# A change to a kernel

A Trainium2 kernel in raw Bass. Each change is traced through the code before it is run; then its result is given, and at the end why.

## The inputs

From the reference program:

~~~python
D_MODEL = 1024
BATCH = 1
SEQ = 256
DEPTH = 2
CHUNK = 64
N_MIXERS = 2
MLSTM_HEADS = 4
MLSTM_DK = 128
MLSTM_DV = 256
CONV_W = 4
POOL_WINDOWS = (2, 4, 8, 16)
POOL_GROUPS = 4
POOL_GW = D_MODEL // POOL_GROUPS
MEM_LEN = 256
XATTN_HEADS = 4
XATTN_HD = D_MODEL // XATTN_HEADS
D_FF = 4 * D_MODEL
N_A = (DEPTH + 1) // 2
N_B = DEPTH // 2
ALPHA = (2 * DEPTH) ** 0.25
BETA = (8 * DEPTH) ** -0.25
LN_EPS = 1e-5
DEPTH_2 = 1
N_DIFF_HEADS = 4
DIFF_HEAD_DIM = 64
DIFF_WIDTH = N_DIFF_HEADS * 2 * DIFF_HEAD_DIM
N_MLA_HEADS = 4
MLA_NOPE_DIM = 128
MLA_ROPE_DIM = 64
MLA_QK_DIM = MLA_NOPE_DIM + MLA_ROPE_DIM
MLA_V_DIM = 128
MLA_Q_RANK = 384
MLA_KV_RANK = 256
MLA_WIDTH = N_MLA_HEADS * MLA_V_DIM
MIX_WIDTH = DIFF_WIDTH + MLA_WIDTH
IN_WIDTH = 3 * DIFF_WIDTH + MLA_Q_RANK + MLA_KV_RANK + MLA_ROPE_DIM
IN_SPLITS = [DIFF_WIDTH, 2 * DIFF_WIDTH, 3 * DIFF_WIDTH,
             3 * DIFF_WIDTH + MLA_Q_RANK, 3 * DIFF_WIDTH + MLA_Q_RANK + MLA_KV_RANK]
N_MOD = 6
EPS = 1e-6
def setup_inputs(seed=0):
    out = dict(first_inputs(seed))
    for name, value in second_inputs(seed + 1).items():
        if name != "x":
            out[name + "_2"] = value
    return out
def setup_inputs(seed=0):
    import zlib
    import numpy as np
    out = dict(_drawn_inputs(seed))
    spreads = {}
    factors = {'mlstm_norm_g': 8.0,
     'pool_scale': 8.0,
     'mlp_b1': 6.071,
     'mlp_b2': 3.276,
     'lambda_q1_2': 3.104,
     'g_q_lat_2': 4.933}
    for name, (base, spread) in spreads.items():
        noise = np.random.default_rng([zlib.crc32(name.encode()), seed]).standard_normal(out[name].shape)
        drawn = base * np.exp(spread * noise) if base else spread * noise
        out[name] = __import__('jax').numpy.asarray(drawn.astype(out[name].dtype))
    for name, factor in factors.items():
        out[name] = (out[name] * factor).astype(out[name].dtype)
    return out
~~~

## The kernel

This version passes the check below. Parts that the changes do not touch are left out, as marked.

~~~python
import math
from contextlib import ExitStack
import numpy as np
import concourse.bass as bass
from concourse import mybir
F32 = mybir.dt.float32
F32R = mybir.dt.float32r
ACT = mybir.ActivationFunctionType
ALU = mybir.AluOpType
AX = mybir.AxisListType.X
ALPHA = 4 ** 0.25
LN_EPS = 1e-5
# ... lines 13 to 15 left out
NS = 4
# ... lines 17 to 24 left out
    def add(self, key):
        self.n += 1
        assert self.at.setdefault(key, self.n) == self.n, key
        return self.sem
# ... lines 29 to 34 left out
    def add(self):
        self.n += 1
        return self.sem
# ... lines 38 to 40 left out
    def then_inc(self, sem, by=1):
        return self
# ... lines 43 to 48 left out
    def add(name, src, a, b):
        out.append((name, src, a, b))
# ... lines 51 to 113 left out
def on_act(s, t, h):
    return h == 1 and (s == "mix" or t == 0)
# ... lines 116 to 123 left out
def build_program(nc, I, out):
    ctx = ExitStack()
    with ctx:
# ... lines 127 to 135 left out
        WH = [sb(f"wh{i}", [128, CH], F32R) for i in range(NS)]
        WL = [sb(f"wl{i}", [128, CH], F32R) for i in range(NS)]
        X = sb("X", [128, 2, 1024])
        U = sb("U", [128, 2, 1024])
        S = sb("S", [128, 8, 256])
        XS = sb("XS", [128, 8, 512], F32R)
        XH, XL = XS[:, :, 0:256], XS[:, :, 256:512]
# ... lines 143 to 150 left out
        FH = [FHT[:, 512 * i:512 * i + 512] for i in range(2)]
        FL = [FLT[:, 512 * i:512 * i + 512] for i in range(2)]
# ... lines 153 to 179 left out
        YH, YL = (w[:, 0:1024].rearrange("p (k c) -> p k c", k=4) for w in (FHT, FLT))
# ... lines 181 to 230 left out
        JX = {"mix": [KV[:, 0:1024], KV[:, 1024:2048]]}
# ... lines 232 to 242 left out
        LAT_H, LAT_L = {1: LAT[:, 0:1792], 2: KHL[:, 2048:3968]}, {1: LAT[:, 2048:3840], 2: LAT[:, 4096:6016]}
# ... lines 244 to 254 left out
        w_hi, w_lo, w_hi0, w_lo0, w_ada, w_pool, w_gated, w_lat_hi, w_lat_lo = (
            count(n) for n in "w_hi w_lo w_hi0 w_lo0 w_ada w_pool w_gated w_lat_hi w_lat_lo".split())
        pe_turn, pe_front, pe_mlstm, pe_rows, pe_xa, pe_mlp, pe_pool, pe_mix, pe_ffn = (
            count("pe_" + n) for n in "turn front mlstm rows xa mlp pool mix ffn".split())
        act_front, act_mlstm, act_y, act_ln, act_xa, act_mlp, act_pool, act_mix, act_ffn = (
            count("act_" + n) for n in "front mlstm y ln xa mlp pool mix ffn".split())
        dve_zero, dve_front, dve_mlstm, dve_y, dve_ln, dve_xa, dve_mlp, dve_mod, dve_mix, dve_ffn = (
            count("dve_" + n) for n in "zero front mlstm y ln xa mlp mod mix ffn".split())
        po_front, po_mlstm, po_ln, po_mix = (count("po_" + n) for n in "front mlstm ln mix".split())
        act_own, dve_own, po_own = (sem(n + "_own") for n in ("act", "dve", "po"))
        def tensor(e):
# ... lines 266 to 274 left out
            def fm(m, a, b, off, o, xh=XH, xl=XL, hi=None, lo=None):
                H, L = WH[m % NS], WL[m % NS]
                at = lambda k: slice(k * b + off, k * b + off + 128)
                e.wait_ge(*w_hi[m])
                for k in range(a):
                    if hi:
                        hi(k)
                    e.matmul(o, H[:, at(k)], xh[:, k, :], start=k == 0, stop=False)
# ... lines 283 to 285 left out
                for k in range(a):
                    if lo:
                        lo(k)
                    f = e.matmul(o, H[:, at(k)], xl[:, k, :], start=False, stop=k == a - 1)
                return f
            def wide(m, key, fs=(0, 1), joined=True):
                H, L = WH[m % NS], WL[m % NS]
                at = lambda k, f: slice(256 * k + 128 * f, 256 * k + 128 * f + 128)
                def high(f):
                    W = bank(key + (f,))
                    e.wait_ge(*w_hi[m])
                    for k in range(8):
                        e.matmul(W[:, :], H[:, at(k, f)], XS[:, k, :], start=k == 0, stop=False)
# ... lines 299 to 311 left out
            def tm(m, a, b, c0, c1, o, t, k0, start, stop, xh=XH, xl=XL, hi=None, lo=None, pick=None, amid=None,
# ... lines 313 to 315 left out
                H, L = WH[m % NS], WL[m % NS]
                e.wait_ge(*w_hi[m])
                for k in range(a):
                    if hi:
                        hi(k)
                    e.matmul(o, xh[:, k0 + k, tk], pick(H, k), start=start and k == 0, stop=False)
# ... lines 322 to 329 left out
                def low_x():
                    for k in range(a):
                        if lo:
                            lo(k)
                        f = e.matmul(o, xl[:, k0 + k, tk], pick(H, k), start=False,
# ... lines 335 to 339 left out
            def rows(stage, j, names, xs, first, last, free=None, amid=None, ts=(0, 1), stops=((512, 1024),) * 2,
                     opens=False, closes=False, late=False):
                ms = [M[n] for n in names]
                for t in ts:
# ... lines 344 to 346 left out
                    for i, (nb, n) in enumerate(order):
# ... lines 348 to 357 left out
                        f = tm(m, 2, 1024, c0, c1, o[:, 0:c1 - c0], t, k0,
                               n == 0 and (first or nb > 0 and opens), n == len(ms) - 1 and (last or nb > 0 and closes),
# ... lines 360 to 373 left out
            def pair(s, names, cnt, free):
# ... lines 375 to 388 left out
                for t in range(2):
# ... lines 390 to 398 left out
                    for n in range(2):
                        p = part(n, t, WH, XL, ln_lo(s, t), stop=True)
                        if t == 0:
                            ln_turn(s, 1, n)
                        elif n == 0:
                            p.then_inc(cnt.add(("first",) + names[0]))
                    p.then_inc(cnt.add(("pair",) + names[t]))
                ends[ms[0]] = cnt[("first",) + names[0]]
# ... lines 407 to 431 left out
            def first():
                Ws = [YB[f][:, 0:256] for f in range(2)]
                for q in range(4):
                    ks = range(2 * q, 2 * q + 2)
                    e.wait_ge(*act_front["x", q])
                    e.wait_ge(*(dve_front["w", q] if q < 3 else w_hi[0]))
                    blocks(Ws, 0, WH, XH, ks, start=True)
                    gs = range(0 if q == 1 else 2 * q, 2 * q + 2)
                    if q > 0:
                        e.wait_ge(*act_front["gates"])
                        gate(GH, XH, gs, start=True)
                    e.wait_ge(*(w_lo0[q] if q < 3 else w_lo[0]))
                    blocks(Ws, 0, WL, XH, ks)
                    if q > 0:
                        e.wait_ge(*dve_front["gates"])
                        gate(GL, XH, gs)
                    if q > 0:
                        e.wait_ge(*dve_front["x", q - 1])
                        blocks(Ws, 0, WH, XL, range(2 * q - 2, 2 * q))
                        gate(GH, XL, range(2 * q - 2, 2 * q))
                e.wait_ge(*dve_front["x", 3])
                gate(GH, XL, range(6, 8), stop=True).then_inc(pe_front.add("gates"))
                return blocks(Ws, 0, WH, XL, range(6, 8), stop=True)
# ... lines 455 to 463 left out
            for n in range(15):
                p = e.matmul(WB[3][:, 0:256], XL[:, 7, 0:128], XL[:, 7, :], start=True, stop=True)
            p.then_inc(pe_front.add("zeros"))
            for j in range(4):
                m = M["in", j]
                if j < 2:
                    p = (first, second)[j]()
# ... lines 471 to 547 left out
            def y(j):
                return ((YH, YL, 2 * j) if j < 2 else (XH, XL, 2 * j)) + (
# ... lines 550 to 557 left out
            def by_row(s):
                return s not in ("mix", "ffn")
# ... lines 560 to 584 left out
            def xattn(i, s, after):
# ... lines 586 to 596 left out
                def scores(h):
# ... lines 598 to 600 left out
                    H, L = halves(FH[h % 2]), halves(FL[h % 2])
                    for t in range(2):
                        o, tk = W[:, 256 * t:256 * t + 256], slice(128 * t, 128 * t + 128)
                        for f in range(2):
                            e.matmul(o, H[:, f, tk], KH[:, 2 * h + f, :], start=f == 0, stop=False)
                        for f in range(2):
                            e.matmul(o, H[:, f, tk], KL_[:, 2 * h + f, :], start=False, stop=False)
# ... lines 608 to 620 left out
                def values(h):
# ... lines 622 to 628 left out
                    def product(d, v, x, m, start=False, stop=False):
                        c = 256 * (h % 2) + 128 * d
                        return e.matmul(W[:, 256 * d:256 * d + 256], v[:, m, h // 2, c:c + 128],
                                        x[:, 256 * m:256 * m + 256], start=start, stop=stop)
                    for d in range(2):
                        for m in range(2):
                            product(d, VMH, PTH, m, start=m == 0)
                        for m in range(2):
                            product(d, VML, PTH, m)
                        e.wait_ge(*dve_xa["pt", i, h])
                        for m in range(2):
                            p = product(d, VMH, PTL, m, stop=m == 1)
                    p.then_inc(pe_xa.add(("v", i, h)))
                def x(h):
                    return (XH, XL, 2 * h, lambda t, k: e.wait_ge(*act_xa["o", i, h]),
# ... lines 644 to 668 left out
            def mlp(i, s, tail=2, amid=None):
                def x(j):
                    if tail == 3 and j == 15:
                        return (XH, XL, 6, lambda t, k: e.wait_ge(*act_mlp["h", i, j]),
# ... lines 673 to 685 left out
                        turned(1)
                    wide(m, ("w1", i, j), fs=(1,) if j == 2 else (0, 1)).then_inc(pe_mlp.add(("w1", i, j)))
                    ends[m] = pe_mlp["w1", i, j]
                def down(js):
                    rows(f"w2{i}", js[0], [("w2", i, n) for n in js], [x(n) for n in js], js[0] == 0, js[-1] == 15,
                         free if js[0] == 0 else None, amid if js[-1] == 15 else None, late=True)
                pair(s, [("w1", i, 0), ("w1", i, 1)], pe_mlp, lambda n: dve_ln["u", s, 0, n])
                up(2)
                down([0])
                for j in range(3, 16):
                    up(j)
                    if j - 2 < 16 - tail:
                        down([j - 2])
                down(list(range(16 - tail, 16)))
            xattn(0, "00", "01")
            mlp(0, "01")
            wm = lambda g, a, c: WM[:, 272 * g + a:272 * g + c]
            ws = [bank(("pool", n)) for n in range(4)]
            e.wait_ge(d_wm, 16)
            P = RAW[N["pool",] % NR]
            for t in range(2):
                for k in range(8):
                    if k % 4 == 0:
                        e.wait_ge(*dve_ln["x", "02", t, k // 4])
                    o = ws[k // 2][:, 256 * (k % 2):256 * (k % 2) + 256]
                    if t == 0:
                        p = e.matmul(o[:, 0:144], X[:, 0, 128 * k:128 * k + 128], wm(k // 2, 0, 144),
                                     start=k % 2 == 0, stop=k % 2 == 1)
                    else:
                        p = e.matmul(o[:, 128:256], X[:, 1, 128 * k:128 * k + 128], wm(k // 2, 144, 272),
                                     start=False, stop=k % 2 == 1, skip_group_check=True)
                    if k % 2:
                        p.then_inc(pe_pool.add((t, k // 2)))
                for g in range(4):
                    if g % 2 == 0:
                        e.wait_ge(*dve_ln["u", "02", t, g // 2])
                    if t == 1 and g == 3:
                        ln_turn("10", 0, 0)
                    if t == g == 0:
                        e.wait_ge(*w_pool["scaled"])
                    e.wait_ge(*act_pool[t, g])
                    for k in range(2):
                        p = e.matmul(YB[2 * t + g // 2][:, 256 * (g % 2):256 * (g % 2) + 256],
                                     S[:, 2 * g + k, 128 * t:128 * t + 128],
                                     P[:, 512 * g + 256 * k:512 * g + 256 * k + 256], start=k == 0, stop=k == 1)
                    if g % 2:
                        p.then_inc(pe_rows.add(("pool", t, g // 2)))
            ln_turn("10", 0, 1)
            xattn(1, "10", "11")
            mlp(1, "11", 3, lambda: ln_turn("mix", 0, 0))
            ln_turn("mix", 0, 1)
            def latent(name, t, amid=None, kl=None):
                width, Y, cuts = {"kl": (320, YB[t], ((0, 0, 6), (1, 0, 2))),
                                  "ql": (384, YB[2 + t], ((1, 640, 3), (2, 0, 5)))}[name]
                e.wait_ge(*dve_ln["u", "12", 0 if name == "kl" else 1, t])
                k0, tk = 0, slice(128 * t, 128 * t + 128)
                for n, (c, at, a) in enumerate(cuts):
                    new, apart = name == "kl", c > 0
                    if not apart:
                        m = M["lat", c]
                    H, L = (LAT_H[c], LAT_L[c]) if apart else (WH[m % NS], WL[m % NS])
                    hi, lo = ln_hi("mix", t, k0), ln_lo("mix", t, k0)
                    def product(x, w, k, start=False, stop=False, k0=k0, at=at):
                        return e.matmul(Y[:, 0:width], x[:, k0 + k, tk], w[:, at + k * width:at + k * width + width],
                                        start=start, stop=stop)
                    later = amid is not None and n == 1
                    e.wait_ge(*(w_lat_hi["chunk", c] if apart else w_hi[m]))
                    for ks in (range(4), range(4, 6)) if c == 0 else (range(a),):
                        for k in ks:
                            if new:
                                hi(k)
                            product(XH, H, k, start=n == k == 0)
                        if not later:
                            e.wait_ge(*(w_lat_lo["chunk", c] if apart else w_lo[m]))
                            for k in ks:
                                product(XH, L, k)
                    if t == 0 and new:
                        def lows(ks, stop, product=product, H=H, lo=lo):
                            for k in ks:
                                lo(k)
# ... lines 766 to 788 stand in the diff
                        for k in range(3, a):
                            product(XL, H, k)
                        e.wait_ge(*w_lat_lo["chunk 2, fourth row"])
                        product(XH, L, 3)
                        def last_row(product=product, L=L):
                            e.wait_ge(*w_lat_lo["chunk", 2])
                            product(XH, L, 4, stop=True).then_inc(pe_mix.add(("ql", 0)))
                        return last_row
                    k0 += a
                    if n == 1:
                        p.then_inc(pe_mix.add((name, t)))
                    elif t == 1:
                        p.then_inc(pe_mix.add((name, "first")))
                    if t == 1 and not apart:
                        ends[m] = pe_mix[name, "first" if n == 0 else 1]
            def dv(kh):
                m = M["dv", kh]
                for t in range(2):
                    if kh == 0:
                        e.wait_ge(*act_mix["kl", t])
                    p = tm(m, 4, 512, 0, 512, YB[t][:, :], t, 4 * kh, kh == 0, kh == 1)
                    if kh == 1:
                        p.then_inc(pe_mix.add(("dv", t)))
                if kh == 0:
                    p.then_inc(pe_mix.add(("dv", "half")))
                ends[m] = pe_mix["dv", "half" if kh == 0 else 1]
            def dqk(j):
                m = M["dqk", j]
                if j < 3:
                    wide(m, ("dqk", j), joined=False).then_inc(pe_mix.add(("dqk", j)))
                    ends[m] = pe_mix["dqk", j]
                    return
                W = bank(("dqk", j))
                for f in range(2):
                    p = fm(m, 8, 256, 128 * f, W[:, 256 * f:256 * f + 256])
                p.then_inc(pe_mix.add(("dqk", j)))
                ends[m] = pe_mix["dqk", j]
            def latents():
                for t in range(2):
                    e.wait_ge(*dve_mix["kl", t])
                    turn(("lk", t), lambda k: KL[:, t, 128 * k:128 * k + 128], range(2), pe_turn)
                for t in range(2):
                    e.wait_ge(*dve_mix["ql", t])
                    turn(("lq", t), lambda k: QL[:, t, 128 * k:128 * k + 128], range(3), pe_turn)
            def rope_key():
                W = bank("kpe")
                e.wait_ge(*dve_mix["rt"])
                for t in range(2):
                    p = e.transpose(W[:, 128 * t:128 * t + 128], RT[:, t, :], IDN[:, :])
                p.then_inc(pe_mix.add("kpe"))
            def q_up(j):
                m = M["qup", j]
                for g in range(2):
                    W = bank(("qup", j, g))
                    for f in range(2):
                        new = j == g == f == 0
                        p = fm(m, 3, 512, 256 * g + 128 * f, W[:, 256 * f:256 * f + 256], LQH, LQL,
                               (lambda k: e.wait_ge(*act_mix["lq", 1])) if new else None,
                               (lambda k: e.wait_ge(*dve_mix["lq", 1])) if new else None)
                    p.then_inc(pe_mix.add(("qup", j, g)))
                ends[m] = pe_mix["qup", j, 1]
            def kv_up():
                m = M["kvup",]
                for g in range(2):
                    W = bank(("kup", g))
                    for f in range(2):
                        new = g == f == 0
                        p = fm(m, 2, 1024, 256 * (2 * g + f), W[:, 256 * f:256 * f + 256], LKH, LKL,
                               (lambda k: e.wait_ge(*act_mix["lk", 1])) if new else None,
                               (lambda k: e.wait_ge(*dve_mix["lk", 1])) if new else None)
                    p.then_inc(pe_mix.add(("kup", g)))
                for t in range(2):
                    W = bank(("vup", t))
                    p = tm(m, 2, 1024, 0, 0, W[:, :].rearrange("p (h c) -> p h c", h=4), t, 0, True, True, LKH, LKL,
                           pick=lambda w, k: w[:, 0:2048].rearrange(
                               "p (k h c) -> p k h c", k=2, h=4)[:, k, :, 128:256])
                    p.then_inc(pe_mix.add(("vup", t)))
                ends[m] = pe_mix["vup", 1]
            def diff_s(h):
                for m in range(2):
# ... lines 869 to 924 left out
            def xo(b):
# ... lines 926 to 931 left out
                return XH, XL, 2 * b, hi, lo
# ... lines 933 to 936 left out
            def turn_mix():
                ln_turn("mix", 1, 0)
                ln_turn("mix", 1, 1)
# ... lines 940 to 1018 left out
        def scalar(e):
# ... lines 1020 to 1277 left out
            def mlp(i, R0, tail=2):
                pair_out([("w1", i, 0), ("w1", i, 1)], act_mlp, i)
                for j in range(16):
# ... lines 1281 to 1283 left out
                    if tail == 3 and j == 15:
# ... lines 1285 to 1287 left out
                        e.copy(LAT_H[1], RAW[n % NR][:, 0:1792]).then_inc(w_lat_hi.add(("chunk", 1)))
# ... lines 1289 to 1307 left out
                    if tail == 3 and j == 15:
# ... lines 1309 to 1312 left out
                        e.copy(LAT_H[2][:, 0:960], RAW[n % NR][:, 0:960]).then_inc(w_lat_hi.add("chunk 2, half"))
                        e.copy(LAT_H[2][:, 960:1920], RAW[n % NR][:, 960:1920]).then_inc(w_lat_hi.add(("chunk", 2)))
# ... lines 1315 to 1347 left out
            def mix_square(t, h):
                e.wait_ge(*dve_ln["x", "12", t, h])
                rms_half("mix", t, h)
# ... lines 1351 to 1355 left out
            def mix_between():
                mix_square(1, 0)
                mix_square(1, 1)
                scaled("mix", 1, 1)
            mix_square(0, 0)
            scaled("mix", 0, 1)
            e.wait_ge(*dve_mod["mc"])
            norm("mix", lambda k: MC[:, 8 + k:9 + k], lambda k: MC[:, k:k + 1], mix_between)
# ... lines 1364 to 1385 left out
            def latents():
                for name, n, H, c in (("lk", 2, LKH, C_GK), ("lq", 3, LQH, C_GQ)):
                    for t in range(2):
                        W = bank_of.get((name, t), WB[0])
                        e.wait_ge(*pe_turn[name, t])
                        for k in range(n):
                            f = e.activation(H[:, k, 128 * t:128 * t + 128], W[:, 128 * k:128 * k + 128], ACT.Identity,
# ... lines 1393 to 1538 left out
            for t, name in enumerate(("gate", "up")):
                e.wait_ge(*pe_ffn["pair", name, 0])
                e.activation(SG[0][:, 256 * t:256 * t + 256], YB[t][:, 0:256], ACT.Silu
                             ).then_inc(act_ffn.add(("g", 0) if t else ("g", 0, "first")))
# ... lines 1543 to 1588 left out
        def vector(e):
# ... lines 1590 to 1593 left out
            def lo_to(m):
                while at[0] < len(chunks) and at[1] <= m:
# ... lines 1596 to 1611 left out
                    H, L = WH[m_ % NS], WL[m_ % NS]
                    e.wait_ge(*w_hi[m_])
                    if name[0] == "qup":
                        for (h, s), (l, _) in zip(qup_parts(H, raw), qup_parts(L, raw)):
                            f = e.tensor_tensor(l, s, h.bitcast(F32), ALU.subtract)
                    else:
                        f = e.tensor_tensor(L[:, 0:a * b], raw[:, 0:a * b], H[:, 0:a * b].bitcast(F32), ALU.subtract)
# ... lines 1619 to 1628 left out
            e.memset(XL[:, 7, :].bitcast(F32), 0.0).then_inc(dve_zero.add("x"))
# ... lines 1630 to 1634 left out
            for q in range(4):
# ... lines 1636 to 1653 left out
                e.tensor_tensor(XL[:, ks, :], S[:, ks, :], XH[:, ks, :].bitcast(F32), ALU.subtract
# ... lines 1655 to 1705 left out
            def mem_lows(*qs):
                for q in qs:
                    e.wait_ge(*act_mlstm["mt", q])
                    e.tensor_tensor(XL[:, 2 * q:2 * q + 2, :], S[:, 2 * q:2 * q + 2, :],
# ... lines 1710 to 1829 left out
            def y_blocks(q):
                for t in range(2):
# ... lines 1832 to 1834 left out
                    for n in range(4):
                        k = 4 * q + n
                        H, L = (XH, XL) if q else (YH, YL)
                        p = e.scalar_tensor_tensor(L[:, k, tk], W[:, 128 * n:128 * n + 128],
                                                   PC[:, C_NG + k:C_NG + k + 1], H[:, k, tk].bitcast(F32),
# ... lines 1840 to 1859 left out
            def rms_low(s, t, q):
                tk = slice(128 * t, 128 * t + 128)
                e.wait_ge(*(dve_ln if on_dve(t, q) else act_ln)["hi", s, t, q])
                e.tensor_tensor(XL[:, 2 * q:2 * q + 2, tk], S[:, 2 * q:2 * q + 2, tk],
                                XH[:, 2 * q:2 * q + 2, tk].bitcast(F32), ALU.subtract
                                ).then_inc(dve_ln.add(("lo", s, t, q)))
            class Norm:
# ... lines 1867 to 1919 left out
                def low(self, t, h):
# ... lines 1921 to 1924 left out
                    e.tensor_tensor(XL[at_], W[:, :].rearrange("p (k c) -> p k c", k=4), XH[at_].bitcast(F32),
                                    ALU.subtract).then_inc(dve_ln.add(("lo", s, t, h)))
                    freed["ln", s, t, h] = dve_ln["lo", s, t, h]
                def first(self):
                    self.centre(0, 0)
                    self.centre(0, 1)
                    self.scale(0, 0)
                    self.scale(0, 1)
# ... lines 1933 to 1943 left out
            def layer_norm(i, j, rows, x_in, between=None):
# ... lines 1945 to 1947 left out
                n.first()
# ... lines 1949 to 1951 left out
            def xattn(i):
# ... lines 1953 to 1967 left out
                def values(h):
                    W = bank_of.get(("xv", i, h), WB[0])
                    e.wait_ge(*act_xa["o", i, h])
                    e.tensor_tensor(XL[:, 2 * h:2 * h + 2, :], halves(W[:, :]),
# ... lines 1972 to 2011 left out
            def mlp(i, R0, late=None, tail=2):
                def low(j):
                    RS = R0[:, 512 + 512 * (j % 2):1024 + 512 * (j % 2)]
                    e.wait_ge(*act_mlp["h", i, j])
                    if tail == 3 and j == 15:
                        e.tensor_tensor(XL[:, 6:8, :], halves(RS), XH[:, 6:8, :].bitcast(F32), ALU.subtract
# ... lines 2018 to 2029 left out
                for j in range(16):
                    if j > 0:
                        lo_to(M["w1", i, max(j, 2)] + 3)
                    if tail == 3 and j == 15:
                        n = N["lat", 1]
                        e.wait_ge(*w_lat_hi["chunk", 1])
                        e.tensor_tensor(LAT_L[1], RAW[n % NR][:, 0:1792], LAT_H[1].bitcast(F32), ALU.subtract
                                        ).then_inc(w_lat_lo.add(("chunk", 1)))
                    if j > 1:
                        hidden(j)
                        lo_to(M["w2", i, min(j - 2, 16 - tail)] + 3)
                    low(j)
                    if 4 <= j < 8:
                        n, b_in = bv_of.get(("b2", i), (0, (d_bv[0], 16)))
                        t, h = divmod(j - 4, 2)
                        cs = slice(512 * h, 512 * h + 512)
                        e.wait_ge(*b_in)
                        e.scalar_tensor_tensor(X[:, t, cs], BV[n][:, cs], 1 / ALPHA, X[:, t, cs], ALU.mult, ALU.add
                                               ).then_inc(dve_mlp.add(("b2", i, t, h)))
                    if late and j == 14:
                        late()
                lo_to(M["w2", i, 16 - tail] + 3)
            layer_norm(0, 0, "wout", lambda t, h: (d_x[t], 16), lambda: lo_part(M["wout", 2] + 3, 1792))
            lo_to(M["wout", 3] + 3)
            xattn(0)
            layer_norm(0, 1, "wo0", lambda t, h: dve_ln["x", "00", t, h])
            lo_to(M["wo", 0, 3] + 3)
            mlp(0, TMP)
            n02 = Norm(0, 2, "w20", lambda t, h: dve_mlp["b2", 0, t, h])
            n02.head(0, 0)
            n02.head(0, 1)
            n02.first()
            n02.summed(1)
            n02.centre(1, 0)
            n02.centre(1, 1)
            n02.scale(1, 0)
            n02.scale(1, 1)
            n10 = Norm(1, 0, "pool", lambda t, h: dve_ln["x", "02", t, h], lambda h: pe_pool[1, 2 * h + 1])
            n10.summed(0)
            n10.first()
            n10.second()
            lo_to(M["w2", 0, 15] + 3)
            xattn(1)
            layer_norm(1, 1, "wo1", lambda t, h: dve_ln["x", "10", t, h])
            lo_to(M["wo", 1, 3] + 3)
            def modulation():
                e.wait_ge(*w_ada[N["ada", 23]])
                step(e.tensor_tensor(MC[:, :], MS[:, :], PC[:, C_BA:C_BA + 48], ALU.add))
                for a, g in ((8, C_GM), (32, C_GF)):
                    p = e.scalar_tensor_tensor(MC[:, a:a + 8], MC[:, a:a + 8], 1.0, PC[:, g:g + 8], ALU.add, ALU.mult)
                p.then_inc(dve_mod.add("mc"))
            mlp(1, KV, modulation, 3)
            n12 = Norm(1, 2, "w21", lambda t, h: dve_mlp["b2", 1, t, h])
            def rms_z(s, t, h):
                cs = slice(512 * h, 512 * h + 512)
                e.wait_ge(*po_ln["r", s, t])
                e.tensor_scalar(U[:, t, cs], X[:, t, cs], cols(("rms", s, t), 4)[:, 3:4], None, ALU.mult
                                ).then_inc(dve_ln.add(("z", s, t, h)))
            def rms_square(s, t, h, x):
                cs = slice(512 * h, 512 * h + 512)
                e.wait_ge(*x)
                e.scalar_tensor_tensor(JX[s][t][:, cs], X[:, t, cs], 1 / 1024, X[:, t, cs], ALU.mult, ALU.mult,
                                       accum_out=cols(("rms", s, t), 4)[:, h:h + 1]
                                       ).then_inc(dve_ln.add(("ms", s, t, h)))
            def rms_mean(s, t, parts):
                w = cols(("rms", s, t), 4)
                for p in parts:
                    e.wait_ge(*p)
                e.tensor_scalar(w[:, 2:3], w[:, 1:2], w[:, 0:1], EPS, ALU.add, ALU.add
                                ).then_inc(dve_ln.add(("mean", s, t)))
            def third_low(c0, c1):
                cs = slice(c0, c1)
                return e.tensor_tensor(LAT_L[2][:, cs], RAW[N["lat", 2] % NR][:, cs], LAT_H[2][:, cs].bitcast(F32),
                                       ALU.subtract)
            g, b = lambda k: MC[:, 8 + k:9 + k], lambda k: MC[:, k:k + 1]
            e.wait_ge(*w_lat_hi["chunk 2, half"])
            third_low(0, 960)
            e.wait_ge(*w_lat_hi["chunk", 2])
            third_low(960, 1152).then_inc(w_lat_lo.add("chunk 2, first rows"))
            n12.head(0, 0)
            n12.head(0, 1)
            n12.first()
            rms_square("mix", 0, 1, dve_ln["x", "12", 0, 1])
            rms_mean("mix", 0, (act_ln["ms", "mix", 0, 0], dve_ln["ms", "mix", 0, 1]))
# ... lines 2114 to 2132 stand in the diff
            for q in range(4):
                rms_low("mix", 1, q)
            def lambda_sums():
                e.wait_ge(d_lam, 64)
                step(e.tensor_tensor(LB[:, 0:2, :], LB[:, 0:2, :], LB[:, 2:4, :], ALU.mult))
                e.tensor_reduce(LAM[:, 0:2], LB[:, 0:2, :], AX, ALU.add).then_inc(dve_mix.add("lam1"))
            def minus_lambda():
                e.wait_ge(*act_mix["lam"])
                e.scalar_tensor_tensor(LAM[:, 2:3], LAM[:, 1:2], LAMBDA_INIT, LAM[:, 0:1], ALU.subtract, ALU.subtract
                                       ).then_inc(dve_mix.add("lam"))
            def latent(name, t, dst, n):
                w = cols((name, t), 2)
                e.wait_ge(*po_mix[name, t])
                e.tensor_scalar(dst[:, 0:n], dst[:, 0:n], w[:, 1:2], None, ALU.mult).then_inc(dve_mix.add((name, t)))
            def latents():
                for name, n, H, L, c in (("lk", 2, LKH, LKL, C_GK), ("lq", 3, LQH, LQL, C_GQ)):
                    for t in range(2):
                        W, tk = bank_of.get((name, t), WB[0]), slice(128 * t, 128 * t + 128)
                        e.wait_ge(*act_mix[name, t])
                        for k in range(n):
                            p = e.scalar_tensor_tensor(L[:, k, tk], W[:, 128 * k:128 * k + 128],
                                                       PC[:, c + k:c + k + 1], H[:, k, tk].bitcast(F32),
                                                       ALU.mult, ALU.subtract)
                        p.then_inc(dve_mix.add((name, t)))
                        freed[name, t] = dve_mix[name, t]
            def rotary():
                cs, sn = TR[:, 0], TR[:, 1]
                kr = KL[:, :, 256:320]
                e.wait_ge(d_tb, 64)
                e.wait_ge(*dve_mix["kl", 1])
                for o, (a, b), op in ((0, (cs, sn), ALU.subtract), (32, (sn, cs), ALU.add)):
                    e.tensor_tensor(RA[:, 0], kr[:, :, 0:32], a, ALU.mult)
                    step(e.tensor_tensor(RA[:, 1], kr[:, :, 32:64], b, ALU.mult))
                    e.tensor_tensor(RT[:, :, o:o + 32], RA[:, 0], RA[:, 1], op)
                    p = e.tensor_tensor(RT[:, :, o + 64:o + 96], RA[:, 0], RA[:, 1], op)
                    if o == 0:
                        step(p)
                p.then_inc(dve_mix.add("rt"))
            def q_turned(j):
                W = bank_of.get(("qup", j, 1), WB[0])
                e.wait_ge(*pe_mix["qup", j, 1])
                e.tensor_tensor(QT2[0], W[:, 0:256], CS[:, 0, :], ALU.mult)
                e.tensor_tensor(QT2[1], W[:, 256:512], CS[:, 1, :], ALU.mult).then_inc(dve_mix.add(("qt", j)))
                freed["qup", j, 1] = dve_mix["qt", j]
            def q_sum(j):
                e.wait_ge(*dve_mix["qt", j])
                e.tensor_tensor(QPE[:, j, :], QT2[0], QT2[1], ALU.add).then_inc(dve_mix.add(("qpe", j)))
            def masked(W, E, tb, scale, key):
                e.scalar_tensor_tensor(E[:, 0:128], W[:, 0:128], scale, tb[:, 128:256], ALU.mult, ALU.add)
                e.scalar_tensor_tensor(E[:, 128:384], W[:, 128:384], scale, tb, ALU.mult, ALU.add
                                       ).then_inc(dve_mix.add(("in",) + key))
            def rows_max(E, w, c, key):
                e.wait_ge(*dve_mix[("in",) + key])
                e.tensor_reduce(w[:, c:c + 1], E[:, 0:128], AX, ALU.max, negate=True)
                e.tensor_reduce(w[:, c + 1:c + 2], E[:, 128:384], AX, ALU.max, negate=True
                                ).then_inc(dve_mix.add(("max",) + key))
            def diff_in(h, m):
                e.wait_ge(d_tb, 64)
                if h > 1 and m == 0:
                    e.wait_ge(*pe_mix["pt", "m", h - 2])
                e.wait_ge(*pe_mix["ds", h, m])
                masked(bank_of.get(("ds", h, m), WB[0]), E2[h % 2][m], TB[h], 64 ** -0.5, ("d", h, m))
                freed["ds", h, m] = dve_mix["in", "d", h, m]
            def diff_max(h, m):
                rows_max(E2[h % 2][m], cols(("ds", h), 12), 4 * m, ("d", h, m))
            def diff_e(h):
                E, w = E2[h % 2], cols(("ds", h), 12)
                e.wait_ge(*dve_mix["lam"])
                e.wait_ge(*act_mix["exp", "d", h, 1])
                w2 = w[:, 0:8].rearrange("p (m c) -> p m c", m=2)[:, :, 2:4]
                step(e.reciprocal(w[:, 8:12].rearrange("p (m c) -> p m c", m=2), w2))
                e.tensor_scalar(w[:, 10:12], w[:, 10:12], LAM[:, 2:3], None, ALU.mult)
                for c, a in ((0, slice(0, 128)), (1, slice(128, 384))):
                    step(e.tensor_scalar(E[0][:, a], E[0][:, a], w[:, 8 + c:9 + c], None, ALU.mult))
                    p = e.scalar_tensor_tensor(E[0][:, a], E[1][:, a], w[:, 10 + c:11 + c], E[0][:, a],
                                               ALU.mult, ALU.add)
                p.then_inc(dve_mix.add(("e", h)))
            def diff_v(h):
                W, w, OT = bank_of.get(("do", h), WB[0]), cols(("do", h), 4), OTS[h % 2]
                e.wait_ge(*po_mix["do", h])
# ... lines 2213 to 2237 left out
            def mla_v(h):
                W = bank_of.get(("mo", h), WB[0])
                e.wait_ge(*act_mix["mo", h])
                e.tensor_tensor(XL[:, 4 + h, :], W[:, 0:256], XH[:, 4 + h, :].bitcast(F32), ALU.subtract
                                ).then_inc(dve_mix.add(("mo", h)))
                freed["mo", h] = dve_mix["mo", h]
            def merged(b):
                e.wait_ge(*act_mix["xd", b])
                e.tensor_tensor(XL[:, 2 * b:2 * b + 2, :], DQ[:, 2 * b:2 * b + 2, :],
# ... lines 2247 to 2347 left out
            rms_low("ffn", 0, 0)
            rms_low("ffn", 0, 1)
            rms_z("ffn", 1, 0)
            rms_low("ffn", 0, 2)
            rms_z("ffn", 1, 1)
            rms_low("ffn", 0, 3)
            evac("ffn", 1, 1, g, b)
            evac("ffn", 1, 3, g, b)
            for q in range(4):
                rms_low("ffn", 1, q)
            lo_to(M["gate", 1])
            def product(j, W):
                n = j % 2
                e.wait_ge(*act_ffn["g", j])
                if j > 1:
                    e.wait_ge(*act_ffn["h", j - 2])
                e.tensor_tensor(SU[n], W, SG[n], ALU.mult).then_inc(dve_ffn.add(("u", j)))
# ... lines 2365 to 2372 left out
            for t in range(2):
                ts = slice(256 * t, 256 * t + 256)
                e.wait_ge(*act_ffn[("g", 0) if t else ("g", 0, "first")])
# ... lines 2376 to 2380 left out
            for j in range(1, 10):
# ... lines 2382 to 2387 left out
                product(j, US)
# ... lines 2389 to 2433 left out
        def gpsimd(e):
# ... lines 2435 to 2531 left out
            for t in range(2):
                ln_stats("12", (t,))
                rms_stats("mix", (t,))
# ... lines 2535 to 2562 left out
        def sync(e):
            def load(n):
                if n >= NR:
                    before = chunks[n - NR][0]
                    e.wait_ge(*(w_ada[n - NR] if before[0] == "ada" else
                                pe_rows["pool", 1, 1] if before[0] == "pool" else
                                w_lat_lo["chunk", before[1]] if before in (("lat", 1), ("lat", 2)) else w_lo[M[before]]))
# ... lines 2570 to 2683 left out
~~~

## The check

Each version is built for the chip and then run in the instruction-level simulator with its race detector on. The run must end, and the outputs must be finite and agree with the reference within bounds. A version can fail by a data race, a semaphore race, a deadlock, NaN or inf, wrong values, a read of memory that it has not written, or a refusal by the build. The simulator fills memory that was never written with NaN and refuses most reads of bytes that still belong to an earlier tile. The race detector takes semaphore waits and drains, with what follows from them, as order. Queue order serves between TensorE's matmuls and transposes, except in the row-tile case below; on another engine it does not order a compute instruction's write after an earlier compute instruction's read, whatever the distance. It also counts as data races, when nothing orders them, two engines on one PSUM bank and 32-partition quadrant, reads included; two matmuls from different row tiles of one tiling mode into one bank and quadrant; and two Pool instructions in which different Q7 cores both read or both write the same 16 partitions, the cores being counted from each operand's start partition. A wait on an engine's compute instruction covers its earlier compute instructions. Most reads of SBUF or PSUM bytes last written under another tensor's name are refused, padding included.

## Change 1, to the kernel above

~~~diff
--- before.py
+++ after.py
@@ -766,23 +766,24 @@
                                 p = product(XL, H, k, stop=stop and k == ks[-1])
                             return p
                         if n == 0:
-                            lows(range(4), False)
-                            rest = [lambda first=lows: first(range(4, 6), False)]
+                            lows(range(2), False)
+                            rest = [lambda first=lows: first(range(2, 6), False)]
                         else:
                             rest.append(lambda: lows(range(2), True).then_inc(pe_mix.add(("kl", 0))))
                             return rest
                     elif not later:
-                        for k in range(a):
+                        for k in range(2 if t == 0 else a):
                             if new:
                                 lo(k)
                             p = product(XL, H, k, stop=n == 1 and k == a - 1)
+                        third = lambda product=product, H=H: product(XL, H, 2)
                     else:
-                        product(XL, H, 0)
                         e.wait_ge(*w_lat_lo["chunk 2, first rows"])
                         for k in range(3):
                             product(XH, L, k)
                         kl[0]()
-                        for k in range(1, 3):
+                        third()
+                        for k in range(3):
                             product(XL, H, k)
                         amid()
                         kl[1]()
@@ -2114,19 +2115,20 @@
             n12.total(1, 0)
             rms_z("mix", 0, 0)
             n12.moments(1, 0)
+            third_low(1152, 1344)
             evac("mix", 0, 1, g, b)
             rms_low("mix", 0, 0)
             n12.head(1, 1)
-            rms_low("mix", 0, 1)
             n12.centre(1, 0)
             n12.centre(1, 1)
             n12.scale(1, 0)
             n12.scale(1, 1)
+            rms_low("mix", 0, 1)
             rms_low("mix", 0, 2)
-            rms_low("mix", 0, 3)
             rms_mean("mix", 1, (act_ln["ms", "mix", 1, 0], act_ln["ms", "mix", 1, 1]))
             rms_z("mix", 1, 0)
-            third_low(1152, 1536).then_inc(w_lat_lo.add("chunk 2, fourth row"))
+            rms_low("mix", 0, 3)
+            third_low(1344, 1536).then_inc(w_lat_lo.add("chunk 2, fourth row"))
             evac("mix", 1, 1, g, b)
             third_low(1536, 1920).then_inc(w_lat_lo.add(("chunk", 2)))
             evac("mix", 1, 3, g, b)
~~~

### Trace

1. The diff, hunk by hunk.
 - PE, `latent("kl", 0)`, first cut: the early low-half products shrink from `range(4)` to `range(2)`. The deferred `rest[0]` grows from `range(4, 6)` to `range(2, 6)`. Touches `XL` rows 2..5, bank `YB[0]`, and the `ln_lo` waits.
 - PE, the `elif not later` branch: the bound becomes `2 if t == 0 else a`, and a closure `third` for `product(XL, H, 2)` is made.
 - PE, the `later` branch: `product(XL, H, 0)` moves from before the "first rows" wait to after `kl[0]()`, and `third()` runs after `kl[0]()`. Bank `YB[2]`.
 - DVE: `third_low(1152, 1536)` is split at 1344, its first half moving up after `n12.moments(1, 0)`.
 - DVE: `rms_low("mix", 0, 1)` moves after `n12.scale(1, 1)`, and `rms_low("mix", 0, 3)` moves after `rms_z("mix", 1, 0)`. This changes the order of `dve_ln` increments.

2. `kl`, t=0, n=0: c=0, at=0, a=6, k0=0. The high products run for k=0..5, each preceded by `hi(k)`. `lows(range(2), False)` then calls `lo(0)`, `lo(1)` and reads `XL` rows 0 and 1. `rest[0]` holds `first=lows`, bound at creation, so a later redefinition of `lows` does not reach it. It calls `lo(k)` for k=2..5 and covers rows 2..5. Its `product`, `H` and `lo` are defaults of the n=0 cut, so k0=0 and at=0 stay. Rows 0..5 each appear exactly once.

3. `kl`, t=0, n=1: k0=6, a=2. `rest.append(lambda: lows(range(2), True)...)` reads the `lows` of n=1, since the function returns there. It covers rows 6 and 7, with stop on its last. All eight low rows are therefore accumulated in `YB[0]`, and `kl[1]` runs after `kl[0]`, so the stop is still last.

4. `ql`, t=0, n=0: c=1, at=640, a=3, k0=0. Does the shorter loop lose a row or read one too early? `XL` rows 0 and 1 are read with no wait here because `new` is False. The `lo` wait for block 0 stands earlier on PE, in `lows(range(2), False)`. Row 2 belongs to `rms_low("mix", 0, 1)`, which writes `XL[:, 2:4, 0:128]`. It is now read only by `third()`, after `kl[0]()` has called `lo(2)`. That closes the read.

5. `third` binds `product=product, H=H`. That `product` has defaults k0=0 and at=640, and `H` is `LAT_H[1]`. Its weights are columns 640+768=1408 to 1792, the end of `LAT_H[1]`, which is 1792 wide. The variable survives into the n=1 trip of the same call. Would it be unbound or stale? n=0 always takes the `elif` for `ql`, since `later` needs n == 1, so it is bound.

6. `ql`, t=0, n=1: c=2, at=0, a=5, k0=3. The deciding call with `amid` and `kl` is left out. The branch itself calls `kl[0]`, `amid` and `kl[1]`, so that call supplies them. Low rows: k=0..2 read `XL` rows 3, 4, 5, all covered by `kl[0]`'s waits. `range(3, a)` reads rows 6 and 7 after `kl[1]()`. Every product of `ql` 0 appears once: rows 0, 1, 2 with chunk 1 and rows 3..7 with chunk 2. `last_row` still carries the stop and the `("ql", 0)` increment.

7. Does t=1 change? The bound is `a` there, so the stop at `k == a - 1` and the later `p.then_inc` see the same `p`. For `ql` 0, n=0, neither `n == 1` nor `t == 1` holds, so `p` goes unused. The accumulation interleaves `YB[0]` and `YB[2]`, which are separate banks. By the Trainium skill's PSUM page, `first_mm` clears bits only in its own bank, so the open groups do not disturb each other.

8. DVE: `third_low(1152, 1344)`. It reads `RAW[N["lat", 2] % NR]` and `LAT_H[2]` columns 960..1920. `e.wait_ge(*w_lat_hi["chunk", 2])` stands above on DVE, before `third_low(960, 1152)`, so the source is complete. The raw slot is not reloaded before `w_lat_lo["chunk", 2]`, which comes later still. It writes `LAT[:, 5248:5440]`. Whether another name lies under `LAT` is in lines left out. The neighbouring columns to 5248 are already written earlier by DVE, and no printed reader uses the new columns in between.

9. "chunk 2, fourth row": row k=3 at width 384 is columns 1152..1536. The increment now rides `third_low(1344, 1536)`, and `third_low(1152, 1344)` precedes it on DVE. A wait on an engine's compute instruction covers its earlier compute instructions, so `product(XH, L, 3)` sees all 384 columns. "First rows" still ends at 1152 = 3 × 384. The order of `w_lat_lo` keys is unchanged.

10. DVE: `rms_low("mix", 0, 1)` after the scales. It waits for the hi of block 1 (from DVE's own `evac("mix", 0, 1)` or from ACT, by `on_dve`), and the evacuation is earlier on the queue. The centre and scale calls work on LN "12" data, which `rms_low` (`S`, `XH`, `XL`) does not touch. `head(1, 1)` now stands directly before `centre(1, 0)`. The same shape, `n12.head(0, 1)` then `n12.first()`, starts with `centre(0, 0)`, a different half from the head's. The bodies are left out, but `rms_low` increments nothing and waits on nothing that those calls name by key.

11. Is there a cycle? PE's `kl[0]` needs lo 1 and lo 2. DVE reaches them after `head(1, 1)`, `centre(1, *)`, `scale(1, *)`. These need the w21 rows of t=1, which stand in `mlp(1, ...)`, ahead of every latent product on PE. They do not need `kl[0]`.

12. Next, `rms_mean("mix", 1, ...)` waits for ACT's two squares. `mix_square(1, h)` waits for `dve_ln["x", "12", 1, h]`, and the scales of t=1 are now all issued before. The ACT pass over "mix" t=0 needs `ln_turn("mix", 0, *)`, both before the latents on PE. So the mean does not depend on lo 3 or on a latent.

13. `rms_low("mix", 0, 3)` follows `rms_z("mix", 1, 0)`, which needs `po_ln["r", "mix", 1]`, produced from the mean. PE's `kl[1]` waits for lo 3 after `amid()`. `amid` itself is left out; `turn_mix` is the visible candidate, whose turns need z of t=1. z (1, 0) precedes lo 3 on DVE, and `scaled("mix", 1, 1)` is on ACT. DVE then meets `third_low(1344, 1536)` before `evac("mix", 1, 1)`, which needs PE's turn (1, 0). PE therefore gets lo 3 and the fourth row without DVE first waiting on PE's later work. No cycle.

14. Hazards of the moved writes. `rms_low` only moves later, so the earlier w2 reads of `XL` stay ordered through the hi wait, which follows PE's turn. `rms_z("mix", 1, 0)` now precedes `rms_low(0, 3)` and so loses that instruction's wait on hi 3. It writes `U[:, 1, 0:512]`, while hi 3 concerns `S` and `XH`. Its own chain through x, squares, mean and `po_ln` is intact.

15. Semaphore counts: `dve_ln` increments come only from DVE in the printed lines, and waits are looked up by key. A later position for lo 1 and lo 3 raises their values consistently, and no wait value is a literal.

16. Weighing: no row is lost, no group stops early, and no cycle appears. The riskiest new access is `third()` on `XL` row 2, closed by `lo(2)` inside `kl[0]()`. What remains open is only aliasing under `LAT` and bodies left out. The forecast is a pass.

Verdict before the run: it passes the check (chance of passing: 88 in 100).

### Result

The version passed the check. It also gave the right result on a Trainium2 chip.

## Why change 1 passed

A near version failed with a data race:

~~~text
RaceCondition: Single-core race (core 0)
WRITE(XS) without proper synchronization with prior op READ(XS) which is PE instruction #3317, but this WRITE is only synchronized with PE instructions through #3281.
Prior Instruction I-8690 :  PE Matmult out=[dt.float32@YB2_set:[[512, 128], [1, 384]]] in=[dt.float32r@KHL_set+2048:[[4096, 128], [1, 384]], dt.float32r@XS_set+1792:[[4096, 128], [1, 128]]] start_tensor_calc=False stop_tensor_calc=False tile_size=(128, 128) tile_position=(0, 0) 
[cut]
~~~

From that version to this one:

~~~diff
--- before.py
+++ after.py
@@ -779,5 +779,4 @@
                         third = lambda product=product, H=H: product(XL, H, 2)
                     else:
-                        product(XL, H, 0)
                         e.wait_ge(*w_lat_lo["chunk 2, first rows"])
                         for k in range(3):
@@ -785,5 +784,5 @@
                         kl[0]()
                         third()
-                        for k in range(1, 3):
+                        for k in range(3):
                             product(XL, H, k)
                         amid()
~~~

The fragile place is the low half of mixer rows 2 and 3 of the first token half. `rms_low("mix", 0, 1)` writes `XL[:, 2:4, tk]`, and the change moves it behind `n12.scale(1, 1)`. PE formerly waited for those rows in `lows(range(4), False)`; now it waits only for rows 0 and 1 there, and rows 2 to 5 come in `rest[0]`, which runs as `kl[0]()`. Every other read of rows 2 and 3 must therefore follow `kl[0]()`.

The near version kept `product(XL, H, 0)` ahead of the "first rows" wait. In that branch `k0` is 3, so it reads `XL` row 3: 3 × 512 + 256 = 1792, the offset in `XS_set+1792`; `KHL_set+2048` is `LAT_H[2]`, and `YB2` is the `ql` bank. No wait held that read until the row was written. The message names PE #3317 as the unsynchronized read; the writer is not named, and likely it is `rms_low("mix", 0, 1)`. In the earlier passing kernel the `lo(2)` of `lows(range(4), False)` protected the same read.

Here `for k in range(3)` stands after `kl[0]()`, whose `lo(k)` covers rows 2 to 5, and `third()` does too. The rule, from the check and the message, is that a read by one engine and a write by another of one SBUF range need order from semaphore waits or drains, with what follows from them.

The trace in hindsight. The forecast was right. Steps 4 and 6 decided it: row 2 goes through `third()` and rows 3, 4, 5 through `for k in range(3)`, all after `kl[0]()`. The near run confirms the row-3 side of this, which the trace covered in step 6 although its last step named row 2 as riskiest. One detail of the trace is false: step 8 says that `third_low(1152, 1344)` reads `LAT_H[2]` columns 960..1920, but it reads only columns 1152..1344 of `RAW` and `LAT_H[2]`; 960..1920 is the range of ACT's copy that raises `w_lat_hi["chunk", 2]`. The conclusion of that step, that the source is complete, does not change. Steps 6 and 13 rested on the left-out call that supplies `kl` and `amid`; step 10 on left-out `Norm` bodies; step 8 left aliasing under `LAT` open. The pass settles those doubts for the simulator's run, and the chip run gave the right result.

To carry over. When a shared wait is narrowed or deferred, list every later read that relied on it without a wait of its own, adding each cut's row offset (`k0`), and check that each now follows the new wait.
